# Head-outer order for the indexer score accumulation, earlier partial modulation sums on VectorE, later operand memsets on GpSimd, and an earlier start for the first pair projections

A Trainium2 kernel in raw Bass, reviewed for correctness before it was run.

## The reference

~~~python
import jax, jax.numpy as jnp
from jax import lax
import numpy as np
D_MODEL = 1024
BATCH = 1
SEQ = 512
DEPTH = 1
HEAD_DIM = 64
H_FOX = 8
H_DSA = 8
W_FOX = H_FOX * HEAD_DIM
W_DSA = H_DSA * HEAD_DIM
MIX_WIDTH = W_FOX + W_DSA
H_IDX = 8
D_IDX = 64
TOPK_MAX = 256
Q_BLOCK = 128
EPS = 1e-6
IN_WIDTHS = (
    W_FOX, W_FOX, W_FOX,
    H_FOX,
    W_FOX,
    W_DSA, W_DSA, W_DSA,
    H_IDX * D_IDX,
    D_IDX,
    H_IDX,
    W_DSA,
)
N_IN = sum(IN_WIDTHS)
IN_SPLITS = tuple(int(v) for v in np.cumsum(IN_WIDTHS)[:-1])
kernel_name = "hybrid_fox_dsa_adaln_block"
def _rmsnorm(x, gain):
    x32 = x.astype(jnp.float32)
    y = x32 * lax.rsqrt(jnp.mean(x32 * x32, axis=-1, keepdims=True) + EPS)
    return y.astype(x.dtype) * gain
def _to_blocks(a):
    b, s = a.shape[:2]
    return jnp.swapaxes(a.reshape(b, s // Q_BLOCK, Q_BLOCK, *a.shape[2:]), 0, 1)
def _from_blocks(a):
    a = jnp.swapaxes(a, 0, 1)
    return a.reshape(a.shape[0], -1, *a.shape[3:])
def _alibi_slopes(n_heads):
    i = jnp.arange(1, n_heads + 1, dtype=jnp.float32)
    return jnp.exp2(-8.0 * i / n_heads)
def fox_attention(q, k, v, log_f):
    s_len = q.shape[1]
    scale = HEAD_DIM ** -0.5
    cum_f = jnp.cumsum(log_f.astype(jnp.float32), axis=1)
    cum_f_keys = jnp.swapaxes(cum_f, 1, 2)
    pos = jnp.arange(s_len)
    def block(args):
        qb, fq, tq = args
        logits = jnp.einsum('bqhd,bshd->bhqs', qb, k).astype(jnp.float32) * scale
        logits = logits + (jnp.swapaxes(fq, 1, 2)[..., :, None] - cum_f_keys[..., None, :])
        causal = pos[None, :] <= tq[:, None]
        logits = jnp.where(causal[None, None], logits, -jnp.inf)
        p = jax.nn.softmax(logits, axis=-1).astype(v.dtype)
        return jnp.einsum('bhqs,bshd->bqhd', p, v)
    out = lax.map(block, (_to_blocks(q), _to_blocks(cum_f), pos.reshape(-1, Q_BLOCK)))
    return _from_blocks(out)
def dsa_attention(q, k, v, q_idx, k_idx, w_idx):
    s_len = q.shape[1]
    top_k = min(TOPK_MAX, s_len // 4)
    scale = HEAD_DIM ** -0.5
    idx_scale = (D_IDX ** -0.5) * (H_IDX ** -0.5)
    slopes = _alibi_slopes(H_DSA)
    pos = jnp.arange(s_len)
    gather = jax.vmap(lambda arr, ii: arr[ii])
    def block(args):
        qb, qib, wb, tq = args
        s_h = jnp.einsum('bqhi,bsi->bqhs', qib, k_idx).astype(jnp.float32)
        index_score = jnp.einsum('bqh,bqhs->bqs', wb.astype(jnp.float32), jax.nn.relu(s_h)) * idx_scale
        causal = pos[None, :] <= tq[:, None]
        index_score = jnp.where(causal[None], index_score, -jnp.inf)
        _, sel = lax.top_k(index_score, top_k)
        k_sel = gather(k, sel)
        v_sel = gather(v, sel)
        logits = jnp.einsum('bqhd,bqkhd->bhqk', qb, k_sel).astype(jnp.float32) * scale
        dist = (tq[None, :, None] - sel).astype(jnp.float32)
        logits = logits - slopes[None, :, None, None] * dist[:, None]
        valid = sel <= tq[None, :, None]
        logits = jnp.where(valid[:, None], logits, -jnp.inf)
        p = jax.nn.softmax(logits, axis=-1).astype(v.dtype)
        return jnp.einsum('bhqk,bqkhd->bqhd', p, v_sel)
    out = lax.map(block, (_to_blocks(q), _to_blocks(q_idx), _to_blocks(w_idx),
                          pos.reshape(-1, Q_BLOCK)))
    return _from_blocks(out)
def setup_inputs(seed: int = 0) -> dict:
    key = jax.random.key(seed)
    ks = jax.random.split(key, 10)
    f32 = jnp.float32
    x = jax.random.normal(ks[0], (BATCH, SEQ, D_MODEL), f32)
    c = jax.random.normal(ks[1], (BATCH, D_MODEL), f32)
    w_mod = jax.random.normal(ks[2], (DEPTH, D_MODEL, 3 * D_MODEL), f32) * (0.5 * D_MODEL ** -0.5)
    b_mod = jax.random.normal(ks[3], (DEPTH, 3 * D_MODEL), f32) * 0.02
    norm_gain = 1.0 + 0.05 * jax.random.normal(ks[4], (DEPTH, D_MODEL), f32)
    w_in = jax.random.normal(ks[5], (DEPTH, D_MODEL, N_IN), f32) * (D_MODEL ** -0.5)
    b_forget = jax.random.normal(ks[6], (DEPTH, H_FOX), f32) * 0.1
    w_out = jax.random.normal(ks[7], (DEPTH, MIX_WIDTH, D_MODEL), f32) * (MIX_WIDTH ** -0.5)
    final_gain = 1.0 + 0.05 * jax.random.normal(ks[8], (D_MODEL,), f32)
    return {"x": x, "c": c, "w_mod": w_mod, "b_mod": b_mod, "norm_gain": norm_gain,
            "w_in": w_in, "b_forget": b_forget, "w_out": w_out, "final_gain": final_gain}
def reference(x, c, w_mod, b_mod, norm_gain, w_in, b_forget, w_out, final_gain):
    b, s, _ = x.shape
    c_act = jax.nn.silu(c)
    for layer in range(DEPTH):
        mod = c_act @ w_mod[layer] + b_mod[layer]
        shift, scale, gate = jnp.split(mod, 3, axis=-1)
        h = _rmsnorm(x, norm_gain[layer]) * (1.0 + scale[:, None, :]) + shift[:, None, :]
        proj = h @ w_in[layer]
        (q_a, k_a, v_a, f_logit, g_a,
         q_b, k_b, v_b, q_i, k_i, w_i, g_b) = jnp.split(proj, IN_SPLITS, axis=-1)
        log_f = jax.nn.log_sigmoid((f_logit + b_forget[layer]).astype(jnp.float32))
        y_a = fox_attention(q_a.reshape(b, s, H_FOX, HEAD_DIM),
                            k_a.reshape(b, s, H_FOX, HEAD_DIM),
                            v_a.reshape(b, s, H_FOX, HEAD_DIM), log_f).reshape(b, s, W_FOX)
        y_a = y_a * jax.nn.silu(g_a)
        y_b = dsa_attention(q_b.reshape(b, s, H_DSA, HEAD_DIM),
                            k_b.reshape(b, s, H_DSA, HEAD_DIM),
                            v_b.reshape(b, s, H_DSA, HEAD_DIM),
                            q_i.reshape(b, s, H_IDX, D_IDX), k_i, w_i).reshape(b, s, W_DSA)
        y_b = y_b * jax.nn.silu(g_b)
        y = jnp.concatenate([y_a, y_b], axis=-1) @ w_out[layer]
        x = x + gate[:, None, :] * y
    return _rmsnorm(x, final_gain)
_drawn_inputs = setup_inputs
def setup_inputs(seed=0):
    import zlib
    import numpy as np
    out = dict(_drawn_inputs(seed))
    spreads = {}
    factors = {'b_mod': 3.366, 'norm_gain': 2.771, 'b_forget': 8.0}
    for name, (base, spread) in spreads.items():
        noise = np.random.default_rng([zlib.crc32(name.encode()), seed]).standard_normal(out[name].shape)
        drawn = base * np.exp(spread * noise) if base else spread * noise
        out[name] = __import__('jax').numpy.asarray(drawn.astype(out[name].dtype))
    for name, factor in factors.items():
        out[name] = (out[name] * factor).astype(out[name].dtype)
    return out
~~~

## The kernel before

This version passed the check below.

Parts that the change does not touch are left out, as marked.

~~~python
from contextlib import ExitStack
import numpy as np
import concourse.bass as bass
from concourse import mybir
ALU = mybir.AluOpType
ACT = mybir.ActivationFunctionType
F32 = mybir.dt.float32
F32R = mybir.dt.float32r
P = 128
D_MODEL = 1024
SEQ = 512
HEAD = 64
N_HEAD = 16
N_FOX = 8
N_IDX = 8
TOPK = min(256, SEQ // 4)
EPS = 1e-6
KC = D_MODEL // P
QT = SEQ // P
PAIRS = N_HEAD // 2
T_QIDX = 1
T_PAIR = 5
N_TILES = T_PAIR + 4 * PAIRS
N_WO = 8
HALF = D_MODEL // 2
FOLD = 64
FROW = 96
BIG = 1.0e30
LOW = -3.0e38
TAKEN = -3.4e38
ROUNDS = TOPK // 8
IDX_SCALE = HEAD ** -0.5 * N_IDX ** -0.5
LAST_TILE_N = 2 * P
W_STAGE = 4
FIRST = 4
GROUP = 2
N_GROUP = KC // GROUP
ROWS_V = KC - 2
GATE_PAIR = PAIRS - 2
def n_keys(i):
    return (i + 1) * P
def n_cols(i):
    return max(LAST_TILE_N, n_keys(i))
def score_at(i):
    return sum(n_keys(j) for j in range(1, i))
def plan_ring():
# ... lines 47 to 52 left out
RING = plan_ring()
RING_AT = {item: e for e, item in enumerate(RING)}
def split_no(item):
    return item[1] if item[0] == "w" else N_TILES + item[1]
def build(nc, small_rows, x, w_mod, b_gate, w_tiles, b_forget, w_out, final_gain, out):
    ctx = ExitStack()
    with ctx:
# ... lines 60 to 69 left out
        def sem(name):
            return ctx.enter_context(nc.semaphore(name))
# ... lines 72 to 150 left out
        bank = [ctx.enter_context(nc.psum_tensor(f"bank{i}", [P, SEQ], F32)) for i in range(8)]
# ... lines 152 to 177 left out
        s_xn = sem("x_normalised")
        s_xt = sem("x_transposed")
        s_xe = sem("x_evacuated")
        s_hf = sem("h_ready")
# ... lines 182 to 186 left out
        s_hi = sem("tile_hi_evacuated")
        s_ev = sem("tile_evacuated")
        s_kwf = sem("tile0_copied")
        s_wt = sem("index_weights_transposed")
# ... lines 191 to 196 left out
        s_ir = sem("index_relu")
        s_ia = sem("index_accumulated")
        s_tk = sem("topk_steps")
        s_dup = [sem(f"pair_operands_doubled{i}") for i in range(2)]
        s_th = sem("g_tanh")
# ... lines 202 to 213 left out
        s_yb = sem("y_bottom_copied")
        s_ys = sem("y_summed")
        s_yg = sem("y_gated")
        s_yhi = sem("y_hi")
        s_ylo = sem("y_lo")
        s_gz = sem("gate_acc_zeroed")
        s_ga = sem("gate_accumulated")
        s_gb = sem("gate_broadcast")
        s_gs = sem("gate_stored")
        s_o = sem("output_products")
        s_ot = sem("output_gated")
        s_or = sem("residual_added")
        s_sq2 = sem("final_square_sums")
        s_part = sem("first_half_shares")
        s_v2 = sem("final_variances")
        s_rstd2 = sem("final_rstd_ready")
        s_fgm = sem("first_half_gained")
        s_fin0 = sem("first_half_finished")
        s_fin = sem("rows_finished")
        s_out = sem("rows_stored")
        def tile_no(p, c):
            return T_PAIR + 4 * p + c
        def hi_count(t):
            return t + 1 if t < T_PAIR else T_PAIR + 2 * ((t - T_PAIR) // 4) + (t - T_PAIR) % 4 + 1
        IDX_STEPS = [(i, h) for i in range(1, QT) for h in range(N_IDX)]
        ROUND_LIST = [(i, r) for i in range(1, QT) for r in range(ROUNDS)]
        ROUND_SLOTS = 4 * 8
        BANK_X = [0, 1, 2, 3, 4, 5, 0, 1]
        def done_tile(p, j):
            return tile_no(p, 3) + j // 2
        def tile_bank(t):
            return [pj[0], pj[1], ps[0], ps[1], pt[0]][t] if t < T_PAIR else pj[t % 2]
        def split_of(t):
            if t < FIRST:
                return first_hi[:, t, :, :], first_lo[:, t, :, :]
            if t == FIRST:
                return w4_hi[:, :, :], w4_lo[:, :, :]
            return w_hi[:, t % 2, :, :], w_lo[:, t % 2, :, :]
        def splits_before(item):
            n = split_no(item)
            return N_GROUP + n - FIRST
        O_GROUPS = [(hf, i) for hf in range(2) for i in range(QT)]
        O_EARLY = 2
        def wo_parts(hf):
            return (wo0_hi, wo0_lo) if hf == 0 else (wo1_hi, wo1_lo)
        block = ctx.enter_context(nc.Block())
        def pt_copy(act, a, n):
            i, hp = n % 4, (n // 4) % 2
            act.wait_ge(s_tr, n + 1)
            if n // 4 >= 2:
                act.wait_ge(s_pv, n // 4 - 1)
            if n == 0:
                act.wait_ge(s_const, 4 + 8 + 1 + 8 + 4 + 4)
            a.activation(pt_hi[:, hp, 0:i + 1, i * P:(i + 1) * P],
                         pt[n % 2][:, 0:n_keys(i)].rearrange("p (j q) -> p j q", q=P), ACT.Copy).then_inc(s_pth, 1)
        def y_bottom(act, a, hh):
            act.wait_ge(s_pv, hh + 1)
# ... lines 271 to 277 left out
        def _(sp):
# ... lines 279 to 290 left out
            load_mod(0, 1)
            for gr in range(N_GROUP):
                if gr >= 2:
                    sp.wait_ge(s_macc, ROWS_V * (gr - 1))
                    sp.wait_ge(s_macc2, 3 * (gr - 1))
                if gr:
                    load_mod(gr, 0)
# ... lines 298 to 301 left out
            def load(e):
                kind, n = RING[e]
                if e >= W_STAGE:
# ... lines 305 to 307 left out
                    else:
                        sp.wait_ge(s_wlo, max(N_GROUP, splits_before(was) + 1))
                slot = w_in[:, e % W_STAGE, :, :]
                if kind == "w":
# ... lines 312 to 323 left out
            def double(t):
                if t == 0:
                    sp.wait_ge(s_hi, 1)
                    copy(ki_hi[HEAD:P, :], ki_hi[0:HEAD, :]).then_inc(s_kid, 16)
                    sp.wait_ge(s_ev, 1)
                    copy(ki_lo[HEAD:P, :], ki_lo[0:HEAD, :]).then_inc(s_kid, 16)
                if t < T_PAIR:
# ... lines 331 to 352 left out
            doubled = 0
            for e in range(FIRST, len(RING)):
                if RING[e] == ("g", 0):
                    sp.wait_ge(s_gz, 2)
                    sp.dma_start(gate_acc[0:1, :], b_gate).then_inc(s_bgate, 16)
                load(e)
                upto = RING[e][1] - 3 if RING[e][0] == "w" and e > FIRST else \
                    N_TILES if e == RING_AT[("o", 0)] + 1 else doubled
                for t in range(doubled, upto):
                    double(t)
                doubled = max(doubled, upto)
                if RING[e] == ("o", 3):
                    sp.wait_ge(s_proj, N_TILES)
# ... lines 366 to 376 left out
        def _(pool):
# ... lines 378 to 380 left out
            g.memset(ident[:, :], 0.0).then_inc(s_ident, 1)
            g.memset(ones[:, :], 1.0).then_inc(s_const, 1)
            pool.wait_ge(s_ident, 1)
            g.affine_select(out=ident[:, :], in_=ident[:, :], compare_op=ALU.not_equal, fill=1.0, base=0,
                            pattern=[[-1, P]], channel_multiplier=1).then_inc(s_ident, 1)
            g.memset(tri[:, :], 0.0).then_inc(s_const, 1)
            pool.wait_ge(s_const, 2)
            g.affine_select(out=tri[:, SEQ - P:SEQ], in_=tri[:, SEQ - P:SEQ], compare_op=ALU.is_ge, fill=BIG,
                            base=0, pattern=[[-1, P]], channel_multiplier=1).then_inc(s_const, 1)
            g.memset(slope[:, :], 0.0).then_inc(s_const, 1)
            for h in range(N_HEAD - N_FOX):
                pool.wait_ge(s_const, 4 + h)
                g.affine_select(out=slope[:, :], in_=slope[:, :], compare_op=ALU.not_equal,
                                fill=2.0 ** -(8.0 * (h + 1) / (N_HEAD - N_FOX)), base=-h,
                                pattern=[[0, 1]], channel_multiplier=1).then_inc(s_const, 1)
            g.iota(keyno_i[:, :], pattern=[[1, SEQ]], base=0, channel_multiplier=0).then_inc(s_const, 1)
            def inv_root(i, s_from, s_to):
                pool.wait_ge(s_from, i % QT + 1)
                g.tensor_tensor(rstd[:, i:i + 1], var[:, i:i + 1], power[:, :], ALU.pow).then_inc(s_to, 1)
            def mod_sum(gr):
                acc = mod_acc2[:, gr % 2, :, :]
                pool.wait_ge(s_mod_in[2 * gr + 1], 32)
                if gr == 0:
                    pool.wait_ge(s_cact, 2)
                if gr >= 2:
                    pool.wait_ge(s_mred, gr - 1)
                last = mod_in[:, gr % 2, KC - 1, :, :]
                g.tensor_scalar(acc, mod_in[:, gr % 2, ROWS_V, :, :], c_act[:, ROWS_V:ROWS_V + 1], 1.0,
                                ALU.mult, ALU.mult).then_inc(s_macc2, 1)
                g.tensor_scalar(last, last, c_act[:, KC - 1:KC], 1.0, ALU.mult, ALU.mult).then_inc(s_macc2, 1)
                pool.wait_ge(s_macc2, 3 * gr + 2)
                g.tensor_tensor(acc, acc, last, ALU.add).then_inc(s_macc2, 1)
            pool.wait_ge(s_gz, 1)
            for i in range(QT):
                inv_root(i, s_var, s_rstd)
            mod_sum(0)
            pool.wait_ge(s_xt, 8)
            pool.wait_ge(s_macc2, 3)
            for par in range(2):
                for hd in range(2):
                    g.memset(qk[HEAD:P, par, hd, 1, :].bitcast(F32), 0.0).then_inc(s_const, 1)
                    g.memset(qk[HEAD:P, par, hd, 3, :].bitcast(F32), 0.0).then_inc(s_const, 1)
            pool.wait_ge(s_const, 4 + 8 + 1 + 8)
            for par in range(2):
                for hd in range(2):
                    g.memset(qk[HEAD:HEAD + 2, par, hd, 1, :].bitcast(F32), 1.0).then_inc(s_const, 1)
            pool.wait_ge(s_const, 4 + 8 + 1 + 8 + 4)
            def split_lo(item):
                e = RING_AT[item]
                pool.wait_ge(s_whi, splits_before(item) + 1)
                src = w_in[:, e % W_STAGE, :, :]
                if item[0] == "w":
                    hi, lo = split_of(item[1])
                    g.tensor_tensor(lo, src, hi.bitcast(F32), ALU.subtract).then_inc(s_wlo, 1)
                else:
                    hf, u = divmod(item[1], N_WO // 2)
                    hi, lo = wo_parts(hf)
                    src = src.rearrange("p k c -> p (k c)").rearrange("p (a n) -> p a n", a=2)
                    g.tensor_tensor(lo[:, 2 * u:2 * u + 2, :], src, hi[:, 2 * u:2 * u + 2, :].bitcast(F32),
                                    ALU.subtract).then_inc(s_wlo, 1)
            for gr in range(N_GROUP):
                pool.wait_ge(s_whi, gr + 1)
                k = slice(gr * GROUP, (gr + 1) * GROUP)
                g.tensor_tensor(first_lo[:, :, k, :], w_in[:, 0:FIRST, k, :], first_hi[:, :, k, :].bitcast(F32),
                                ALU.subtract).then_inc(s_wlo, 1)
                if gr + 1 < N_GROUP:
                    mod_sum(gr + 1)
            for t in range(FIRST, T_PAIR + 5):
                split_lo(("w", t))
            pool.wait_ge(s_ia, len(IDX_STEPS))
            pool.wait_ge(s_bias, 4)
            for par in range(2):
                g.memset(pt_hi[:, par, QT - 1, 2 * P:3 * P].bitcast(F32), 0.0).then_inc(s_const, 1)
                g.memset(pt_lo[:, par, QT - 1, 2 * P:3 * P].bitcast(F32), 0.0).then_inc(s_const, 1)
            def scale_probs(n):
                pool.wait_ge(s_rec, n + 1)
                pr = probs[:, n % 3, 0:n_keys(n % 4)]
                g.tensor_scalar(pr, pr, p_rec[:, n % 4:n % 4 + 1], 1.0, ALU.mult, ALU.mult).then_inc(s_pn, 1)
            for p in range(PAIRS):
                for j in range(8):
                    n = 8 * p + j
                    scale_probs(n)
                    if j % 2 == 0 and done_tile(p, j) + 2 < N_TILES:
                        split_lo(("w", done_tile(p, j) + 2))
                    if p == PAIRS - 1 and j < 2:
                        split_lo(("o", 2 * j))
                        split_lo(("o", 2 * j + 1))
                    if p >= 1 and j == 5:
                        pool.wait_ge(s_yhi, p)
                        g.tensor_tensor(y_lo[:, p - 1, :], y_g[:, :], y_hi[:, p - 1, :].bitcast(F32),
                                        ALU.subtract).then_inc(s_ylo, 1)
            pool.wait_ge(s_yhi, PAIRS)
            g.tensor_tensor(y_lo[:, PAIRS - 1, :], y_g[:, :], y_hi[:, PAIRS - 1, :].bitcast(F32),
                            ALU.subtract).then_inc(s_ylo, 1)
# ... lines 475 to 479 left out
        def _(act):
# ... lines 481 to 488 left out
            for i in range(QT):
                for gp in range(2):
                    n = 2 * i + gp
                    act.wait_ge(s_xt, n + 1)
                    a.activation(h_f[:, 4 * gp:4 * gp + 4, i * P:(i + 1) * P],
                                 bank[BANK_X[n]][:, :].rearrange("p (k t) -> p k t", k=4), ACT.Copy)\
                        .then_inc(s_xe, 1)
            def split_hi(item):
# ... lines 497 to 499 left out
                if item[0] == "w":
                    if n > FIRST:
                        act.wait_ge(s_proj, max(FIRST, n - 1))
                    a.activation(split_of(n)[0], src, ACT.Copy).then_inc(s_whi, 1)
                else:
                    hf, u = divmod(item[1], N_WO // 2)
                    if hf == 0:
                        act.wait_ge(s_proj, N_TILES)
                    else:
                        act.wait_ge(s_s, 8 * PAIRS)
                    src = src.rearrange("p k c -> p (k c)").rearrange("p (a n) -> p a n", a=2)
                    a.activation(wo_parts(hf)[0][:, 2 * u:2 * u + 2, :], src, ACT.Copy).then_inc(s_whi, 1)
            def evac(t):
# ... lines 513 to 528 left out
                if c == 3:
                    if p:
                        act.wait_ge(s_ev, tile_no(p - 1, 3) + 1)
                    a.activation(g_th[:, :], src[:, :], ACT.Tanh, scale=0.5).then_inc(s_th, 1)
                    return
                if p == 0 and c == 0:
                    act.wait_ge(s_const, 4 + 8 + 1 + 8 + 4)
                if p >= 2:
                    act.wait_ge(s_s, 8 * (p - 1))
# ... lines 538 to 569 left out
            for m, (i, h) in enumerate(IDX_STEPS):
                act.wait_ge(s_is, m + 1)
                if m >= 2:
                    act.wait_ge(s_ia, m - 1)
                a.activation(relu_s[:, m % 2, 0:n_keys(i)], ps[m % 2][:, 0:n_keys(i)], ACT.Relu).then_inc(s_ir, 1)
                if m in (9, 17):
                    evac(T_PAIR + m // 8)
# ... lines 577 to 628 left out
        def _(dve):
# ... lines 630 to 633 left out
            dve.wait_ge(s_cth, 1)
            v.tensor_scalar(c_th[:, :], c_th[:, :], 0.5, 0.5, ALU.mult, ALU.add).then_inc(s_cact, 1)
            dve.wait_ge(s_cact, 1)
            v.tensor_tensor(c_act[:, :], c_th[:, :], cols[:, 0:KC], ALU.mult).then_inc(s_cact, 1)
            dve.wait_ge(s_cact, 2)
            def mod_sum(gr, rows_):
                acc = mod_acc[:, gr % 2, :, :]
                for k in rows_:
                    dve.wait_ge(s_mod_in[2 * gr + k // (KC // 2)], 32)
                    if k == 0:
                        if gr >= 2:
                            dve.wait_ge(s_mred, gr - 1)
                        v.tensor_scalar(acc, mod_in[:, gr % 2, 0, :, :], c_act[:, 0:1], None, ALU.mult)\
                            .then_inc(s_macc, 1)
                    else:
                        dve.wait_ge(s_macc, ROWS_V * gr + k)
                        v.scalar_tensor_tensor(out=acc, in0=mod_in[:, gr % 2, k, :, :], scalar=c_act[:, k:k + 1],
                                               in1=acc, op0=ALU.mult, op1=ALU.add).then_inc(s_macc, 1)
            mod_sum(0, range(KC // 2))
            for i in range(QT):
                dve.wait_ge(s_ssq, i + 1)
                v.tensor_scalar(var[:, i:i + 1], ssq[:, i:i + 1], 1.0 / D_MODEL, EPS, ALU.mult, ALU.add)\
                    .then_inc(s_var, 1)
            for i in range(QT):
                dve.wait_ge(s_rstd, i + 1)
                v.tensor_scalar(x_norm[:, i, :], x_in[:, i, :], rstd[:, i:i + 1], None, ALU.mult).then_inc(s_xn, 1)
            mod_sum(0, range(KC // 2, ROWS_V))
            for gr in range(N_GROUP):
                if gr:
                    mod_sum(gr, range(ROWS_V))
                ks = slice(gr * GROUP, (gr + 1) * GROUP)
                bias_of = [cols[:, (2 + s) * KC + gr * GROUP:(2 + s) * KC + (gr + 1) * GROUP] for s in range(2)]
                dve.wait_ge(s_mred, gr + 1)
                at_x = 2 * GROUP * gr
                v.tensor_tensor(mod_sh[:, ks], px[:, at_x:at_x + GROUP], bias_of[0], ALU.add).then_inc(s_ab, 1)
                v.tensor_tensor(mod_sc[:, ks], px[:, at_x + GROUP:at_x + 2 * GROUP], bias_of[1], ALU.add)\
                    .then_inc(s_ab, 1)
                dve.wait_ge(s_ab, 3 * gr + 2)
                v.scalar_tensor_tensor(out=mod_a[:, ks], in0=mod_sc[:, ks], scalar=1.0,
                                       in1=cols[:, KC + gr * GROUP:KC + (gr + 1) * GROUP],
                                       op0=ALU.add, op1=ALU.mult).then_inc(s_ab, 1)
                dve.wait_ge(s_ab, 3 * gr + 3)
                if gr == 0:
                    dve.wait_ge(s_xe, 2 * QT)
                for k in range(gr * GROUP, (gr + 1) * GROUP):
                    v.tensor_scalar(h_f[:, k, :], h_f[:, k, :], mod_a[:, k:k + 1], mod_sh[:, k:k + 1],
                                    ALU.mult, ALU.add).then_inc(s_hf, 1)
                for k in range(gr * GROUP, (gr + 1) * GROUP):
                    dve.wait_ge(s_hhi, k + 1)
                    v.tensor_tensor(h_lo[:, k, :], h_f[:, k, :], h_hi[:, k, :].bitcast(F32),
                                    ALU.subtract).then_inc(s_hlo, 1)
            dve.wait_ge(s_const, 4 + 8 + 1)
            v.tensor_scalar(bias_t[0:N_HEAD - N_FOX, :], keyno_i[:, :], slope[:, 0:1], -1.0, ALU.mult, ALU.mult)\
                .then_inc(s_bias, 1)
            v.memset(bias_t[32:32 + N_HEAD - N_FOX, :].bitcast(F32), 0.0).then_inc(s_bias, 1)
            def evac(t):
                src = tile_bank(t)
                if t < T_PAIR:
                    dve.wait_ge(s_hi, hi_count(t))
                    if t == 0:
                        v.tensor_tensor(ki_lo[0:HEAD, :], src[0:HEAD, :], ki_hi[0:HEAD, :].bitcast(F32),
                                        ALU.subtract).then_inc(s_ev, 1)
                        return
                    for hd in range(2):
                        q = q_idx[:, 2 * (t - T_QIDX) + hd, :]
                        ins = v.tensor_tensor(q[HEAD:P, :], src[hd * HEAD:(hd + 1) * HEAD, :],
                                              q[0:HEAD, :].bitcast(F32), ALU.subtract)
                    ins.then_inc(s_ev, 1)
                    return
                p, c = divmod(t - T_PAIR, 4)
                if c == 2:
                    dve.wait_ge(s_proj, t + 1)
                    if p:
                        dve.wait_ge(s_vt, p)
                    v.tensor_copy(v_t[:, :], src[:, :]).then_inc(s_ev, 1)
                    return
                if c == 3:
# ... lines 711 to 713 left out
                    v.scalar_tensor_tensor(out=gg[:, p % 2, :], in0=g_th[:, :], scalar=1.0, in1=src[:, :],
                                           op0=ALU.add, op1=ALU.mult).then_inc(s_ev, 1)
                    return
                dve.wait_ge(s_hi, hi_count(t))
                for hd in range(2):
                    o = qk[:, p % 2, hd, :, :]
                    part = src[hd * HEAD:(hd + 1) * HEAD, :]
                    if c == 0:
                        ins = v.scalar_tensor_tensor(out=o[HEAD:P, 0, :], in0=part, scalar=-(HEAD ** -0.5),
                                                     in1=o[0:HEAD, 0, :].bitcast(F32),
                                                     op0=ALU.mult, op1=ALU.subtract)
                    else:
                        ins = v.tensor_tensor(o[0:HEAD, 3, :], part, o[0:HEAD, 2, :].bitcast(F32), ALU.subtract)
                ins.then_inc(s_ev, 1)
            F = slice(FROW, FROW + N_FOX)
            for t in range(T_PAIR):
                evac(t)
                if t == 0:
                    dve.wait_ge(s_kwf, 1)
                    dve.wait_ge(s_bf, 16)
                    v.tensor_scalar(gz[F, :], kwf[F, :], bf_col[F, 0:1], None, ALU.add).then_inc(s_fg1, 1)
                if t == 2:
                    dve.wait_ge(s_fg2, 3)
                    v.scalar_tensor_tensor(out=glf[F, :], in0=gz[F, :], scalar=0.0, in1=gl[F, :],
                                           op0=ALU.min, op1=ALU.subtract).then_inc(s_fg1, 1)
                    v.memset(g_one[F, :], 1.0).then_inc(s_fg1, 1)
                    dve.wait_ge(s_fg1, 3)
                    v.tensor_tensor_scan(gcum[F, :], g_one[F, :], glf[F, :], 0.0, ALU.mult, ALU.add)\
                        .then_inc(s_fg1, 1)
                    dve.wait_ge(s_fg1, 4)
                    v.tensor_copy(bias_t[F, :], gcum[F, :]).then_inc(s_bias, 1)
                    dve.wait_ge(s_bias, 3)
                    v.tensor_tensor(bias_t[FOLD:FOLD + N_FOX, :], gcum[F, :], bias_t[F, :].bitcast(F32),
                                    ALU.subtract).then_inc(s_bias, 1)
                if t == 3:
                    dve.wait_ge(s_wt, 1)
                    v.tensor_scalar(w_row[:, :, :],
                                    px[:, :].rearrange("p (i f) -> p i f", i=QT)[:, :, FOLD:FOLD + N_IDX],
                                    IDX_SCALE, None, ALU.mult).then_inc(s_wr, 1)
                    dve.wait_ge(s_wr, 1)
            evac(T_PAIR)
            for m, (i, h) in enumerate(IDX_STEPS):
                sc = score[:, score_at(i):score_at(i) + n_keys(i)]
                dve.wait_ge(s_ir, m + 1)
                rl = relu_s[:, m % 2, 0:n_keys(i)]
                if h == 0:
                    v.tensor_scalar(sc, rl, w_row[:, i, 0:1], None, ALU.mult).then_inc(s_ia, 1)
                else:
                    dve.wait_ge(s_ia, m)
                    v.scalar_tensor_tensor(out=sc, in0=rl, scalar=w_row[:, i, h:h + 1], in1=sc,
                                           op0=ALU.mult, op1=ALU.add).then_inc(s_ia, 1)
                if h == N_IDX - 1:
                    diag = score[:, score_at(i) + i * P:score_at(i) + n_keys(i)]
                    dve.wait_ge(s_ia, m + 1)
                    v.scalar_tensor_tensor(out=diag, in0=tri[:, SEQ - P:SEQ], scalar=LOW / BIG, in1=diag,
                                           op0=ALU.mult, op1=ALU.add).then_inc(s_tk, 1)
                if m in (9, 17):
                    evac(T_PAIR + m // 8)
            tk = [QT - 1]
            def topk_round(i, r):
                sc = score[:, score_at(i):score_at(i) + n_keys(i)]
                dve.wait_ge(s_tk, tk[0])
                v.max(top8[:, :], sc).then_inc(s_tk, 1)
                dve.wait_ge(s_tk, tk[0] + 1)
                v.match_replace(sc, top8[:, :], sc, TAKEN).then_inc(s_tk, 1)
                tk[0] += 2
                if r == ROUNDS - 1:
                    dve.wait_ge(s_tk, tk[0])
                    v.tensor_scalar(sc, sc, (LOW + TAKEN) / 2, BIG, ALU.is_gt, ALU.mult).then_inc(s_tk, 1)
                    tk[0] += 1
            def invert_sum(n):
                dve.wait_ge(s_exp, n + 1)
                v.reciprocal(p_rec[:, n % 4:n % 4 + 1], p_sum[:, n % 4:n % 4 + 1]).then_inc(s_rec, 1)
            def pt_low(n):
                i, hp = n % 4, (n // 4) % 2
                dve.wait_ge(s_pth, n + 1)
                hi = pt_hi[:, hp, 0:i + 1, i * P:(i + 1) * P].bitcast(F32)
                v.tensor_tensor(pt_lo[:, hp, 0:i + 1, i * P:(i + 1) * P],
                                pt[n % 2][:, 0:n_keys(i)].rearrange("p (j q) -> p j q", q=P), hi,
                                ALU.subtract).then_inc(s_ptl, 1)
            def y_sum(hh):
                dve.wait_ge(s_yb, hh + 1)
                if hh >= 2 and hh % 2 == 0:
                    dve.wait_ge(s_yg, hh // 2)
                v.tensor_tensor(y_f[hh % 2 * HEAD:(hh % 2 + 1) * HEAD, :], py[0:HEAD, :], y_bot[:, :], ALU.add)\
                    .then_inc(s_ys, 1)
            def y_gate(p):
# ... lines 801 to 803 left out
                v.scalar_tensor_tensor(out=y_g[:, :], in0=y_f[:, :], scalar=0.5, in1=gg[:, p % 2, :],
                                       op0=ALU.mult, op1=ALU.mult).then_inc(s_yg, 1)
            def gate_sum(c):
                e = RING_AT[("g", c)]
# ... lines 808 to 812 left out
                v.scalar_tensor_tensor(out=gate_acc[:, :],
                                       in0=w_in[:, e % W_STAGE, :, :].rearrange("p k c -> p (k c)"),
                                       scalar=c_act[:, c:c + 1], in1=gate_acc[:, :],
                                       op0=ALU.mult, op1=ALU.add).then_inc(s_ga, 1)
            done = 0
            for p in range(PAIRS):
                for j in range(8):
# ... lines 820 to 823 left out
                    if n == 4 * N_FOX:
                        dve.wait_ge(s_tk, tk[0])
                    if p < PAIRS // 2 or i == 0:
                        mask = tri[:, SEQ - n_keys(i):SEQ]
                    else:
                        mask = score[:, score_at(i):score_at(i) + n_keys(i)]
                    v.tensor_tensor_reduce(l_neg[:, n % 2, 0:n_keys(i)], ps[n % 2][:, 0:n_keys(i)], mask,
                                           1.0, 3.0e38, ALU.add, ALU.min, l_min[:, n % 4:n % 4 + 1])\
                        .then_inc(s_min, 1)
                    fill = []
# ... lines 834 to 871 left out
            for n, (hf, i) in enumerate(O_GROUPS):
# ... lines 873 to 882 left out
                r = res[:, i, hf * HALF:(hf + 1) * HALF]
                v.tensor_tensor(r, r, o_tmp[:, n % 2, :], ALU.add).then_inc(s_or, 1)
                if hf == 0:
                    dve.wait_ge(s_sq2, n + 1)
                    v.tensor_scalar(ssq_part[:, i:i + 1], ssq[:, QT + n:QT + n + 1], 1.0 / D_MODEL, EPS,
                                    ALU.mult, ALU.add).then_inc(s_part, 1)
                    v.tensor_tensor(r, r, fgain[:, 0:HALF], ALU.mult).then_inc(s_fgm, 1)
                else:
                    dve.wait_ge(s_part, i + 1)
                    dve.wait_ge(s_sq2, n + 1)
                    v.tensor_scalar(var[:, QT + i:QT + i + 1], ssq[:, QT + n:QT + n + 1], 1.0 / D_MODEL,
                                    ssq_part[:, i:i + 1], ALU.mult, ALU.add).then_inc(s_v2, 1)
                    dve.wait_ge(s_rstd2, i + 1)
                    v.scalar_tensor_tensor(out=r, in0=r, scalar=rstd[:, QT + i:QT + i + 1],
                                           in1=fgain[:, HALF:], op0=ALU.mult, op1=ALU.mult).then_inc(s_fin, 1)
        @block.tensor
        def _(pe):
# ... lines 900 to 903 left out
            for i in range(QT):
                pe.wait_ge(s_xn, i + 1)
                for gp in range(2):
# ... lines 907 to 909 left out
                    for k in range(4):
                        ins = t_.transpose(bank[BANK_X[n]][:, k * P:(k + 1) * P],
                                           x_norm[:, i, (4 * gp + k) * P:(4 * gp + k + 1) * P], ident[:, :])
                    ins.then_inc(s_xt, 1)
            pe.wait_ge(s_const, 1)
            pe.wait_ge(s_xe, 2 * QT)
            def reduce_mod(gr):
                pe.wait_ge(s_macc, ROWS_V * (gr + 1))
                pe.wait_ge(s_macc2, 3 * (gr + 1))
                if gr:
                    pe.wait_ge(s_ab, 3 * gr)
# ... lines 921 to 925 left out
                                            ones[:, 0:1], start=(a is mod_acc), stop=(a is mod_acc2))
                ins.then_inc(s_mred, 1)
            reduce_mod(0)
            for gr in range(N_GROUP):
                pe.wait_ge(s_wlo, gr + 1)
                for k in range(gr * GROUP, (gr + 1) * GROUP):
                    pe.wait_ge(s_hlo, k + 1)
                    for t in range(FIRST):
                        hi, lo = split_of(t)
                        for n, (w, h) in enumerate(((lo, h_hi), (hi, h_lo), (hi, h_hi))):
                            ins = t_.matmul(tile_bank(t)[:, :], w[:, k, :], h[:, k, :],
                                            start=(k == 0 and n == 0), stop=(k == KC - 1 and n == 2))
                        if k == KC - 1:
                            ins.then_inc(s_proj, 1)
                    if k == gr * GROUP and gr + 1 < N_GROUP:
                        reduce_mod(gr + 1)
            def project(t, part, parts):
                steps = [(k, s) for k in range(KC) for s in range(3)]
                size = len(steps) // parts
                acc = tile_bank(t)
                hi, lo = split_of(t)
                if part == 0:
                    pe.wait_ge(s_wlo, splits_before(("w", t)) + 1)
                    if t >= T_PAIR:
                        pe.wait_ge(s_ev, max(t - 1, 2))
                for k, s in steps[part * size:(part + 1) * size]:
                    w = lo if s == 0 else hi
                    h = h_lo if s == 1 else h_hi
                    ins = t_.matmul(acc[:, :], w[:, k, :], h[:, k, :],
                                    start=(k == 0 and s == 0), stop=(k == KC - 1 and s == 2))
                if part == parts - 1:
                    ins.then_inc(s_proj, 1)
            project(FIRST, 0, 1)
            project(T_PAIR, 0, 1)
            pe.wait_ge(s_kwf, 1)
            for i in range(QT):
                ins = t_.transpose(px[:, i * P:(i + 1) * P], kwf[:, i * P:(i + 1) * P], ident[:, :])
            ins.then_inc(s_wt, 1)
            for m, (i, h) in enumerate(IDX_STEPS):
                if m == 0:
                    pe.wait_ge(s_kid, 32)
                    pe.wait_ge(s_ev, T_PAIR)
                if m >= 2:
                    pe.wait_ge(s_ir, m - 1)
                q = q_idx[:, h, i * P:(i + 1) * P]
                t_.matmul(ps[m % 2][:, 0:n_keys(i)], q, ki_lo[:, 0:n_keys(i)], start=True, stop=False)
                t_.matmul(ps[m % 2][:, 0:n_keys(i)], q, ki_hi[:, 0:n_keys(i)], start=False, stop=True)\
                    .then_inc(s_is, 1)
                project(T_PAIR + 1 + m // 8, m % 8, 8)
            def transposes(n):
                i = n % 4
# ... lines 977 to 995 left out
            def out_part(n, pairs):
                hf, i = O_GROUPS[n]
                hi, lo = wo_parts(hf)
                for p in pairs:
                    pe.wait_ge(s_ylo, p + 1)
                    pe.wait_ge(s_wlo, splits_before(("o", hf * (N_WO // 2) + p // 2)) + 1)
                    for s in range(3):
                        y = y_lo if s == 0 else y_hi
                        w = lo if s == 1 else hi
                        ins = t_.matmul(bank[n][:, :], y[:, p, i * P:(i + 1) * P], w[:, p, :],
                                        start=(p == 0 and s == 0), stop=(p == PAIRS - 1 and s == 2))
                    if p == PAIRS - 1:
                        ins.then_inc(s_o, 1)
            for p in range(PAIRS):
                for j in range(8):
                    n, i = 8 * p + j, j % 4
                    if n == 0:
                        pe.wait_ge(s_ir, len(IDX_STEPS))
                    if j == 0:
                        pe.wait_ge(s_dup[p % 2], 128 * (p // 2 + 1))
                        pe.wait_ge(s_ev, tile_no(p, 1) + 1)
                    if n >= 2:
                        pe.wait_ge(s_min, n - 1)
# ... lines 1019 to 1025 left out
                    if j == 3:
                        pe.wait_ge(s_ev, tile_no(p, 2) + 1)
                        if p:
                            pe.wait_ge(s_vlo, p)
# ... lines 1030 to 1034 left out
                    elif j >= 1:
                        if j == 1:
                            pe.wait_ge(s_ev, N_TILES)
                        for n2 in range(O_EARLY):
                            out_part(n2, [j - 1])
# ... lines 1040 to 1065 left out
_SMALL = (2 + 3) * D_MODEL // P
def kernel(x, c, w_mod, b_mod, norm_gain, w_in, b_forget, w_out, final_gain):
# ... lines 1068 to 1091 left out
    args = [nc.dram_tensor(name, a.shape, mybir.dt.from_np(a.dtype), kind="ExternalInput").ap()
            for name, a in arrays.items()]
    out = nc.dram_tensor("out", (1, SEQ, D_MODEL), F32, kind="ExternalOutput").ap()
# ... lines 1095 to 1098 left out
~~~

## The change

The change shortens waits between engines in the first half of the kernel. The indexer now walks heads outermost and query blocks innermost, so consecutive VectorE accumulations hit different score regions and each one only has to wait for the step three back; the causal masking of the diagonals follows the loop. VectorE starts the next modulation group before waiting for the current group's reduction. GpSimd postpones the pair-operand memsets until after the first weight splits, and the first two pair projections wait only for the PSUM banks they reuse.

~~~diff
--- before.py
+++ after.py
@@ -234,9 +234,9 @@
         def tile_no(p, c):
             return T_PAIR + 4 * p + c
         def hi_count(t):
             return t + 1 if t < T_PAIR else T_PAIR + 2 * ((t - T_PAIR) // 4) + (t - T_PAIR) % 4 + 1
-        IDX_STEPS = [(i, h) for i in range(1, QT) for h in range(N_IDX)]
+        IDX_STEPS = [(i, h) for h in range(N_IDX) for i in range(1, QT)]
         ROUND_LIST = [(i, r) for i in range(1, QT) for r in range(ROUNDS)]
         ROUND_SLOTS = 4 * 8
         BANK_X = [0, 1, 2, 3, 4, 5, 0, 1]
         def done_tile(p, j):
@@ -413,19 +413,8 @@
             pool.wait_ge(s_gz, 1)
             for i in range(QT):
                 inv_root(i, s_var, s_rstd)
             mod_sum(0)
-            pool.wait_ge(s_xt, 8)
-            pool.wait_ge(s_macc2, 3)
-            for par in range(2):
-                for hd in range(2):
-                    g.memset(qk[HEAD:P, par, hd, 1, :].bitcast(F32), 0.0).then_inc(s_const, 1)
-                    g.memset(qk[HEAD:P, par, hd, 3, :].bitcast(F32), 0.0).then_inc(s_const, 1)
-            pool.wait_ge(s_const, 4 + 8 + 1 + 8)
-            for par in range(2):
-                for hd in range(2):
-                    g.memset(qk[HEAD:HEAD + 2, par, hd, 1, :].bitcast(F32), 1.0).then_inc(s_const, 1)
-            pool.wait_ge(s_const, 4 + 8 + 1 + 8 + 4)
             def split_lo(item):
                 e = RING_AT[item]
                 pool.wait_ge(s_whi, splits_before(item) + 1)
                 src = w_in[:, e % W_STAGE, :, :]
@@ -444,8 +433,19 @@
                 g.tensor_tensor(first_lo[:, :, k, :], w_in[:, 0:FIRST, k, :], first_hi[:, :, k, :].bitcast(F32),
                                 ALU.subtract).then_inc(s_wlo, 1)
                 if gr + 1 < N_GROUP:
                     mod_sum(gr + 1)
+            pool.wait_ge(s_xt, 8)
+            pool.wait_ge(s_macc2, 3 * N_GROUP)
+            for par in range(2):
+                for hd in range(2):
+                    g.memset(qk[HEAD:P, par, hd, 1, :].bitcast(F32), 0.0).then_inc(s_const, 1)
+                    g.memset(qk[HEAD:P, par, hd, 3, :].bitcast(F32), 0.0).then_inc(s_const, 1)
+            pool.wait_ge(s_const, 4 + 8 + 1 + 8)
+            for par in range(2):
+                for hd in range(2):
+                    g.memset(qk[HEAD:HEAD + 2, par, hd, 1, :].bitcast(F32), 1.0).then_inc(s_const, 1)
+            pool.wait_ge(s_const, 4 + 8 + 1 + 8 + 4)
             for t in range(FIRST, T_PAIR + 5):
                 split_lo(("w", t))
             pool.wait_ge(s_ia, len(IDX_STEPS))
             pool.wait_ge(s_bias, 4)
@@ -658,10 +658,14 @@
                 dve.wait_ge(s_rstd, i + 1)
                 v.tensor_scalar(x_norm[:, i, :], x_in[:, i, :], rstd[:, i:i + 1], None, ALU.mult).then_inc(s_xn, 1)
             mod_sum(0, range(KC // 2, ROWS_V))
             for gr in range(N_GROUP):
-                if gr:
-                    mod_sum(gr, range(ROWS_V))
+                if gr == 1:
+                    mod_sum(1, range(ROWS_V))
+                elif gr > 1:
+                    mod_sum(gr, range(ROWS_V // 2, ROWS_V))
+                if 1 <= gr < N_GROUP - 1:
+                    mod_sum(gr + 1, range(ROWS_V // 2))
                 ks = slice(gr * GROUP, (gr + 1) * GROUP)
                 bias_of = [cols[:, (2 + s) * KC + gr * GROUP:(2 + s) * KC + (gr + 1) * GROUP] for s in range(2)]
                 dve.wait_ge(s_mred, gr + 1)
                 at_x = 2 * GROUP * gr
@@ -758,18 +762,18 @@
                 rl = relu_s[:, m % 2, 0:n_keys(i)]
                 if h == 0:
                     v.tensor_scalar(sc, rl, w_row[:, i, 0:1], None, ALU.mult).then_inc(s_ia, 1)
                 else:
-                    dve.wait_ge(s_ia, m)
+                    dve.wait_ge(s_ia, m - 2)
                     v.scalar_tensor_tensor(out=sc, in0=rl, scalar=w_row[:, i, h:h + 1], in1=sc,
                                            op0=ALU.mult, op1=ALU.add).then_inc(s_ia, 1)
-                if h == N_IDX - 1:
-                    diag = score[:, score_at(i) + i * P:score_at(i) + n_keys(i)]
-                    dve.wait_ge(s_ia, m + 1)
-                    v.scalar_tensor_tensor(out=diag, in0=tri[:, SEQ - P:SEQ], scalar=LOW / BIG, in1=diag,
-                                           op0=ALU.mult, op1=ALU.add).then_inc(s_tk, 1)
                 if m in (9, 17):
                     evac(T_PAIR + m // 8)
+            for i in range(1, QT):
+                diag = score[:, score_at(i) + i * P:score_at(i) + n_keys(i)]
+                dve.wait_ge(s_ia, len(IDX_STEPS) - QT + 1 + i)
+                v.scalar_tensor_tensor(out=diag, in0=tri[:, SEQ - P:SEQ], scalar=LOW / BIG, in1=diag,
+                                       op0=ALU.mult, op1=ALU.add).then_inc(s_tk, 1)
             tk = [QT - 1]
             def topk_round(i, r):
                 sc = score[:, score_at(i):score_at(i) + n_keys(i)]
                 dve.wait_ge(s_tk, tk[0])
@@ -946,9 +950,9 @@
                 hi, lo = split_of(t)
                 if part == 0:
                     pe.wait_ge(s_wlo, splits_before(("w", t)) + 1)
                     if t >= T_PAIR:
-                        pe.wait_ge(s_ev, max(t - 1, 2))
+                        pe.wait_ge(s_ev, t - 1 if t >= T_PAIR + 2 else 2)
                 for k, s in steps[part * size:(part + 1) * size]:
                     w = lo if s == 0 else hi
                     h = h_lo if s == 1 else h_hi
                     ins = t_.matmul(acc[:, :], w[:, k, :], h[:, k, :],
~~~

## The check

The check is the build for the chip, then a run in the instruction-level simulator with its race detector on. The run must end, and the outputs must be finite and agree with the reference within bounds. The ways it can end:

A. it passes
B. a data race: two accesses to the same memory (SBUF, PSUM or DRAM) that nothing orders, a PSUM bank conflict among them
C. a semaphore race: a wait that different increments can meet, or an increment or clear that is not ordered with a wait and can change what the wait sees
D. deadlock or hang: instructions wait on each other for ever, whether the build finds the cycle, the simulator stops, or the run times out
E. NaN or inf turns up in an output or on the way
F. wrong values: finite, but they differ from the reference by more than the check allows
G. a read of memory that was never written or still holds another tile's data, or an access out of bounds
H. the build refuses the kernel: no space, an operand or instruction that the hardware rules do not allow, or a check of the builder such as low-precision accumulation
I. the chip stops the program with an error

## The review, before the run

**Score accumulation (least trusted).** `IDX_STEPS` now gives m = 3h + (i-1).
- Step m updates the region last written by step m-3. `dve.wait_ge(s_ia, m - 2)` means steps 0 to m-3 have completed, which is exactly enough. The wait is needed: the Trainium skill's VectorE page says the pipeline drain does not make a same-engine read-after-write safe.
- The branch runs only for h >= 1, so m >= 3 and the wait value is at least 1.
- The three regions start at 0, 256 and 640 with lengths 256, 384 and 512, so they are disjoint.
- Head order within each region is unchanged, so the sums keep their rounding.

**Diagonals.** The last head of block i is m = 20+i, complete at `s_ia` 21+i. The wait is 24-4+1+i = 21+i. Three `s_tk` increments still match `tk = [QT - 1]`, and the first top-k step waits for 3. `tri` is covered by the earlier `s_const` wait of 13.

**Double buffers in that loop.**
- `relu_s[m % 2]` is rewritten after `s_ia >= m-1`, so step m-2 has read it.
- `ps[m % 2]` is rewritten after `s_ir >= m-1`.
- Both depend on m, not on (i, h). ACT and DVE use the same width `n_keys(i)`, since every engine walks the same list.
- Head 7 is not needed earlier than before, and `pe.wait_ge(s_ev, T_PAIR)` at m = 0 already covers all four q tiles.
- `project` and `evac` at m = 9 and 17 are keyed on m, and there are still 24 steps.
- GpSimd's `s_ia` wait for 24 still implies that all index matmuls and relus are done.

**Modulation sums.** DVE order is group 0; group 1 rows 0-5, group 2 rows 0-2; group 2 rows 3-5, group 3 rows 0-2; group 3 rows 3-5.
- Groups stay sequential, so `s_macc` still reaches 6, 12, 18 and 24 at group ends. The row waits `ROWS_V * gr + k` hold; group 2 row 3 waits for 15.
- SP's reload of `mod_in` for group 3 waits for `s_macc` 12 and `s_macc2` 6. Both mean that group 1 is consumed.
- Group 2 writes `mod_acc[:, 0]` after `s_mred >= 1`; group 3 writes `mod_acc[:, 1]` after `s_mred >= 2`. DVE has already passed both values in the preceding iteration.
- No cycle: the early group 2 rows need `s_macc` 6 and `s_macc2` 3. The early group 3 rows need 12 and 6, and `s_macc2` 6 needs only GpSimd's `mod_sum(1)` behind `s_whi >= 1`. `reduce_mod(gr)` still finds `s_ab` at 3*gr, raised one DVE iteration earlier.

**GpSimd memsets.**
- `s_macc2` totals 3 per group over four groups, so `3 * N_GROUP` = 12 is reached by the calls just above.
- `s_const` counts 13 + 8 + 4 = 25 in unchanged order, and the later four make 29.
- ACT's first pair evacuation waits for 25. DVE reaches its pair operands through `s_hi`, and PE through `s_ev` and `s_dup`.
- The memsets need only work that precedes the pair tiles, so ACT's wait cannot close a loop. The ones memset still follows its wait of 21.
- The SP copies of bias rows into `qk` are not visible. They should sit behind `s_hi` or `s_ev` of pair tiles, and this is the one link not read directly.
- An overlay of `qk` on another early live buffer would already have broken the old, earlier memsets.

**Projection waits.**
- Tile 5 uses `pj[1]`, last held by tile 1; `s_ev >= 2` covers it. DVE waited on `s_hi` first, so ACT's read is ordered too.
- Tile 6 uses `pj[0]`, last held by tile 0. Its `kwf` copy is ordered by `pe.wait_ge(s_kwf, 1)`, and PE has also waited for `s_ev` 5 by then.
- Tile 7 needs tile 5 and gets `s_ev >= 6`, as before.
- These waits only became weaker, so they add no deadlock. No bank is shared between an open accumulation and a reader.

**Shapes, dtypes, numerics.** No operand shape or instruction kind changes.

Chances: A 0.88, B 0.05, C 0.01, D 0.03, E 0.005, F 0.015, G 0.005, H 0.004, I 0.001.
Forecast: A

## The result

The version failed with a data race.

~~~text
RaceCondition: Serialization hazard (Pool instruction with Q7 core 4 writing SBUF partitions 64-79 then Pool instruction with Q7 core 0 writing SBUF partitions 64-79): the earlier instruction is Pool instruction #42 and engine Pool is only synchronized with Pool instructions through #41 when the current instruction issues; two Q7 cores both reading, or both writing, the same 16 SBUF partitions at the same time can corrupt data and hang the Pool engine (seen on trn2 hardware). Make the Pool engine wait for the earlier instruction's completion before it issues the current one.
Earlier instruction:
I-462 :  PL TensorTensor wait:S[weights_hi]>=4 out=[dt.float32r@first_lo_93_set+768:[[4096, 128], [1024, 4], [1, 256]]] in=[dt.float32@w_stage_73_set+768:[[4096, 128], [1024, 4], [1, 256]], dt.float32@first_hi_76_set+768:[[4096, 128], [1024, 4], [1, 256]]] op=AluOpType.subtract  update:S[weights_lo]++1
Current instruction:
I-465 :  PL Memset wait:S[mod_accumulated_by_gpsimd]>=12 out=[dt.float32@qk_53_set+524800:[[8192, 64], [1, 512]]] mode=Const constant=0  update:S[constants_ready]++1
~~~

## The repair

A later version passed the same check. Against the failing version:

~~~diff
--- before.py
+++ after.py
@@ -429,19 +429,19 @@
                                     ALU.subtract).then_inc(s_wlo, 1)
             for gr in range(N_GROUP):
                 pool.wait_ge(s_whi, gr + 1)
                 k = slice(gr * GROUP, (gr + 1) * GROUP)
                 g.tensor_tensor(first_lo[:, :, k, :], w_in[:, 0:FIRST, k, :], first_hi[:, :, k, :].bitcast(F32),
                                 ALU.subtract).then_inc(s_wlo, 1)
                 if gr + 1 < N_GROUP:
                     mod_sum(gr + 1)
             pool.wait_ge(s_xt, 8)
-            pool.wait_ge(s_macc2, 3 * N_GROUP)
+            pool.wait_ge(s_wlo, N_GROUP)
             for par in range(2):
                 for hd in range(2):
                     g.memset(qk[HEAD:P, par, hd, 1, :].bitcast(F32), 0.0).then_inc(s_const, 1)
                     g.memset(qk[HEAD:P, par, hd, 3, :].bitcast(F32), 0.0).then_inc(s_const, 1)
             pool.wait_ge(s_const, 4 + 8 + 1 + 8)
             for par in range(2):
                 for hd in range(2):
                     g.memset(qk[HEAD:HEAD + 2, par, hd, 1, :].bitcast(F32), 1.0).then_inc(s_const, 1)
             pool.wait_ge(s_const, 4 + 8 + 1 + 8 + 4)
~~~

## Why

**Where the two instructions come from.** The earlier one, I-462, waits on `weights_hi` >= 4 and writes `first_lo` from offset 768. In the loop `for gr in range(N_GROUP)` the wait is `pool.wait_ge(s_whi, gr + 1)` and the slice starts at `gr * GROUP`. With `gr` = 3 that gives a wait of 4 and a start of 6 × 128 = 768. So it is the split of the last trip.

The current one, I-465, writes `qk` at offset 524800. With a row of 8192 elements that is partition 64, element 512. This is the first zero memset, `qk[HEAD:P, par, hd, 1, :]` with `par` = `hd` = 0.

**What the wait covers.** In each trip the split is issued first and then `mod_sum(gr + 1)`, but only under `if gr + 1 < N_GROUP`. `mod_sum(3)` therefore runs at the end of trip 2, and its final add brings `s_macc2` to 12. Trip 3 issues its split and no `mod_sum`. Pool order is:

1. the add of `mod_sum(3)`, which makes `s_macc2` 12;
2. the split with `gr` = 3, which increments `s_wlo`;
3. `pool.wait_ge(s_macc2, 3 * N_GROUP)`, then the memsets.

The wait for 12 is met by the instruction before the split and says nothing about the split itself. That matches the message: Pool is synchronised through #41, and the hazard is with #42.

**Why it is a hazard between different tensors.** `first_lo` and `qk` are different tensors. The checker looks at which Q7 core touches which 16 partitions. The message assigns partitions 64-79 to core 4 in the split and to core 0 in the memset. The split covers all 128 partitions, while the memset starts at partition 64. Core 0 can finish its part of the split and begin writing 64-79 for the memset while core 4 is still writing 64-79 for the split. The Trainium skill's GPSIMD Engine Reference says that a core starts the next Pool instruction as soon as its own share is done.

**Why the earlier version passed.** There the memsets followed `mod_sum(0)` directly, and `pool.wait_ge(s_macc2, 3)` waited for that call's last instruction, the immediately preceding Pool work. The move put the memsets behind a loop whose last split comes after the last `s_macc2` increment. Scaling the count to 12 kept the semaphore but lost the property that it named the latest Pool instruction.

**The repair.** One line changes: `pool.wait_ge(s_wlo, N_GROUP)` replaces the `s_macc2` wait. `s_wlo` is incremented once per split in this loop, so 4 is reached only when the split of `gr` = 3 has completed. Completion needs all eight cores, and each takes its instructions in order, so the earlier `mod_sum` work is covered too. This removes the overlap rather than hiding it. The wait for `4 + 8 + 1 + 8 + 4` after the memsets, which orders them against the following `split_lo` calls, was already in place.

The rest of the change stayed in the version that passed: the new `IDX_STEPS` order with its `s_ia` waits, the earlier modulation rows on VectorE, and the projection waits. None of it caused this failure.

**Not settled.** The run stops at the first memset, so whether the others would be reported separately is not run. The core assignment for an instruction starting at partition 64 is known only from the message.

## On a chip

Possibly: the tool message says that two Q7 cores writing the same 16 partitions at once can corrupt data and hang the Pool engine, and that this was seen on trn2 hardware. The GPSIMD Engine Reference supports the overlap, since consecutive Pool instructions do not hold the cores together, but the write-against-write damage rests on the message alone. How often the two instructions would really overlap in this kernel is not run.

## The review in hindsight

The step that fell short is "`s_macc2` totals 3 per group over four groups, so `3 * N_GROUP` = 12 is reached by the calls just above." The arithmetic is right, but it answers only whether the wait can be met. It does not ask which Pool instruction the value 12 certifies, or whether that is the last one issued before the memsets.

Two printed lines would have shown that it is not. `if gr + 1 < N_GROUP` means that the last trip issues a split with no `mod_sum` behind it. The split increments `s_wlo`, not `s_macc2`. The core assignment that turns this gap into a hazard was not printed.

The review also assumed that Pool instructions on different tensors need no ordering. Its sentence "The memsets need only work that precedes the pair tiles" treats the moved block as a deadlock question, and the overlay line considers shared bytes only. The old `pool.wait_ge(s_macc2, 3)`, placed after `mod_sum(0)` with only the `s_xt` wait between, together with memsets that start at `HEAD`, was a hint that the wait might be there to drain Pool.

Its arguments on score accumulation, VectorE modulation order and projection waits agree with the later passing version, which kept those changes. The least trust was placed on the score loop, and B got 0.05.

## What to carry to other kernels

When a block of GpSimd instructions that relied on a wait for the Pool work before it moves, ask again which Pool instruction now comes last before it, and check that the wait, or an explicit drain, covers that instruction's completion, for example by naming its own semaphore and the count it reaches. A larger count on the old semaphore can be reachable and still stop one instruction short, above all when a loop's last trip skips a part. Look hardest where a GpSimd instruction starting at a nonzero partition follows one starting at partition 0: the checker may assign the same 16 partitions to different Q7 cores, so a completion wait can be needed even when the tensors are different.
